# A change to a kernel

A Trainium2 kernel in Tile. Each change is traced through the code before it is run; then its result is given, and at the end why.

## The inputs

From the reference program:

~~~python
D_MODEL = 1024
BATCH = 1
SEQ = 256
DEPTH = 1
HEAD_DIM = 64
N_HEADS_MOBA = 8
N_HEADS_SB = 8
MOBA_WIDTH = N_HEADS_MOBA * HEAD_DIM
SB_WIDTH = N_HEADS_SB * HEAD_DIM
N_BRANCHES = 2
IN_WIDTH = 3 * MOBA_WIDTH + 3 * SB_WIDTH + N_BRANCHES * D_MODEL
MOBA_BLOCK = 256
MOBA_TOPK = 3
MOBA_Q_CHUNK = 16
SB_Q_BLOCK = 128
D_FF = 2816
CONV_WIDTH = 3
REL_BUCKETS = 32
REL_MAX_DIST = 128
NORM_EPS = 1e-6
NEG_INF = -1e30
DEPTH_2 = 2
GRID_W = 64
CTX_LEN = 256
EPS = 1e-6
A_WIDTH = D_MODEL // 2
A_CONV_W = 31
B_GROUPS = 4
B_WIDTH = D_MODEL // 2
B_GROUP_DIM = B_WIDTH // B_GROUPS
C_WIDTH = D_MODEL // 2
C_CONV_W = 3
N_Q_HEADS = (D_MODEL // 2) // HEAD_DIM
N_KV_HEADS = max(N_Q_HEADS // 4, 1)
Q_GROUP = N_Q_HEADS // N_KV_HEADS
ATT_WIDTH = N_Q_HEADS * HEAD_DIM
KV_WIDTH = N_KV_HEADS * HEAD_DIM
WINDOW = 128
BLOCK = 128
ROPE_BASE = 10000.0
NEG_INF_2 = -1e30
EVEN_IN = 3 * A_WIDTH + 2 * B_WIDTH
EVEN_MIX = A_WIDTH + B_WIDTH
ODD_MIX = C_WIDTH + ATT_WIDTH
def setup_inputs(seed=0):
    out = dict(first_inputs(seed))
    for name, value in second_inputs(seed + 1).items():
        if name != "x":
            out[name + "_2"] = value
    return out
def setup_inputs(seed=0):
    import zlib
    import numpy as np
    out = dict(_drawn_inputs(seed))
    spreads = {}
    factors = {'b_conv': 4.628,
     'ctx_2': 16.248,
     'c_ctx_2': 7.575,
     'e_norm_2': 8.0,
     'e_b_mod_2': 5.238,
     'e_a_conv_b_2': 8.0,
     'e_a_ln_g_2': 8.0,
     'e_a_ln_b_2': 8.0,
     'e_a_pw_b_2': 8.0,
     'o_norm_2': 7.673,
     'o_b_mod_2': 3.637,
     'o_sink_2': 8.0,
     'final_norm_2': 8.43}
    for name, (base, spread) in spreads.items():
        noise = np.random.default_rng([zlib.crc32(name.encode()), seed]).standard_normal(out[name].shape)
        drawn = base * np.exp(spread * noise) if base else spread * noise
        out[name] = __import__('jax').numpy.asarray(drawn.astype(out[name].dtype))
    for name, factor in factors.items():
        out[name] = (out[name] * factor).astype(out[name].dtype)
    return out
~~~

## The kernel

This version passes the check below. Parts that the changes do not touch are left out, as marked.

~~~python
import math
from contextlib import ExitStack, nullcontext
import numpy as np
import concourse.bass as bass
import concourse.tile as tile
from concourse import mybir
from concourse._compat import with_exitstack
F = mybir.dt.float32
R = mybir.dt.float32r
AF = mybir.ActivationFunctionType
ALU = mybir.AluOpType
PSUM = bass.MemoryType.PSUM
DRAM = bass.MemoryType.DRAM
T = 256
D = 1024
DFF = 2816
KW = {"schedule_with_timeline_sim": True}
NEG = -1e30
EPS = 1e-6
BIG = 13
def _bucket(n):
    n_f = np.maximum(n, 16).astype(np.float32)
    large = 16 + (np.log(n_f / np.float32(16)) / np.float32(math.log(8.0)) * np.float32(16)).astype(np.int32)
    return np.where(n < 16, n, np.minimum(large, 31))
def shape_constants():
    f = np.float32
    p = np.arange(128)
    eye = np.eye(128, dtype=f)
    tri = (p[:, None] >= p[None, :]).astype(f)
    ones = np.ones((128, 128), f)
    swap = np.zeros((128, 128), f)
    swap[p, p ^ 16] = 1.0
    stick = np.where(p[:, None] < p[None, :], 0.0, NEG).astype(f)
# ... lines 34 to 38 left out
    sel[:, 4] = 1.0 / (32 * D)
    sel[:, 5] = 1.0 / (32 * 512)
    k_0 = np.concatenate([eye, sel, ones], axis=1).astype(f)
    k_a = np.concatenate([tri, swap, stick, z, stick], axis=1).astype(f)
    i = np.arange(384)
    n = 255 - i
    hot = np.zeros((32, 384), f)
    hot[_bucket(np.maximum(n, 0)), i] = (n >= 0).astype(f)
    pad = np.where(n >= 0, 0.0, NEG).astype(f)
    k_b = np.concatenate([hot, np.repeat(pad[None], 32, 0)], axis=1).astype(f)
    t = np.arange(T)
    ang = 2.0 * np.pi * ((t[:, None] * t[None, :]) % T) / T
    cs = np.concatenate([np.cos(ang), np.sin(ang)], axis=1) / 16.0
    k_c = cs.reshape(2, 128, 512).transpose(1, 0, 2).reshape(128, 1024).astype(f)
    ang = 2.0 * np.pi * ((p[:, None] * p[None, :]) % 128) / 128
    k_d = (np.concatenate([np.cos(ang), -np.sin(ang)], axis=1) / math.sqrt(128.0)).astype(f)
    inv = np.power(f(10000.0), -np.arange(16, dtype=f) / f(16))
    pos = np.stack([t // 64, t % 64]).astype(f)
    d = p % 64
    a = pos[d // 32] * inv[d % 16][:, None]
    sgn = np.where((d % 32) < 16, -1.0, 1.0).astype(f)[:, None]
    k_e = np.concatenate([np.cos(a), np.sin(a) * sgn], axis=1).astype(f)
    m1 = np.where(p[None, :] >= p[:, None], 0.0, NEG).astype(f)
    m0 = np.where(p[None, :] <= p[:, None], 0.0, NEG).astype(f)
    k_f = np.concatenate([m1, z, z, z, m0, z, z], axis=1).astype(f)
    return {"k_0": k_0, "k_a": k_a, "k_b": k_b, "k_c": k_c, "k_d": k_d, "k_e": k_e, "k_f": k_f}
class Parts:
    def __init__(self, hi, lo, per):
        self.hi, self.lo, self.per = hi, lo, per
    def h(self, k):
        return self.hi[k // self.per][:, k % self.per]
    def l(self, k):
        return self.lo[k // self.per][:, k % self.per]
    def hs(self, k, n):
        return self.hi[k // self.per][:, k % self.per : k % self.per + n]
    def ls(self, k, n):
        return self.lo[k // self.per][:, k % self.per : k % self.per + n]
@with_exitstack
def whole(ctx: ExitStack, tc: tile.TileContext, I, out):
    nc = tc.nc
    V, S, PE, G, Q = nc.vector, nc.scalar, nc.tensor, nc.gpsimd, nc.sync
    cp = ctx.enter_context(tc.tile_pool(name="cp", bufs=1))
    wp = ctx.enter_context(tc.tile_pool(name="wp", bufs=4))
    bp = ctx.enter_context(tc.tile_pool(name="bp", bufs=BIG))
    xp = ctx.enter_context(tc.tile_pool(name="xp", bufs=4))
    tp = ctx.enter_context(tc.tile_pool(name="tp", bufs=6))
    up = ctx.enter_context(tc.tile_pool(name="up", bufs=2))
    sp = ctx.enter_context(tc.tile_pool(name="sp", bufs=8))
    mm = ctx.enter_context(tc.tile_pool(name="mm", bufs=3, space=PSUM))
    at = ctx.enter_context(tc.tile_pool(name="at", bufs=4, space=PSUM))
    sm = ctx.enter_context(tc.tile_pool(name="sm", bufs=1, space=PSUM))
    dp = ctx.enter_context(tc.tile_pool(name="dp", bufs=1, space=DRAM))
    uid = [0]
    def nm(s):
        uid[0] += 1
        return f"{s}_{uid[0]}"
    def big(shape, dt=F, s="b"):
        return bp.tile(shape, dt, tag="b4", name=nm(s))
    def tmp(shape, dt=F, s="t"):
        return tp.tile(shape, dt, tag="t2", name=nm(s))
    def tmp3(shape, s="t3", dt=F):
        return tp.tile(shape, dt, tag="t3", name=nm(s), bufs=4)
    def tmpw(shape, s):
        return tp.tile(shape, F, tag="ws", name=nm(s), bufs=3)
    def small(n, s="s"):
        return sp.tile([128, n], F, tag=f"s{n}", name=nm(s))
    wide = [False, 0]
    def bank(s="ps"):
        if wide[0]:
            wide[1] += 1
            if wide[1] % 2:
                return abank(s)
        return mm.tile([128, 512], F, tag="mm", name=nm(s))
    def abank(s="pa"):
        return at.tile([128, 512], F, tag="at", name=nm(s))
    def two(ap):
        return ap.rearrange("p (a b) -> p a b", a=2)
    def blocks(ap):
        return ap.rearrange("p a (b c) -> p (a b) c", c=128)
    def reverse(ap):
        return blocks(ap)[:, :, ::-1]
    pos = {}
    vT = {}
    def r128(ap):
        return ap.rearrange("(n p) -> n p", p=128)
    def vrows(tl, specs, key, q=None):
        r = 0
        for name, ap in specs:
            n = ap.shape[0]
            (q or G).dma_start(tl[r : r + n, :], ap)
            pos[name] = (key, r)
            r += n
        return r
    def vtrans(key, tl, n):
        ps = abank()
        PE.transpose(ps[:, :n], tl[:n, :], eye[:n, :n])
        o = cp.tile([128, n], F, tag=f"vT{key}", name=f"vT{key}")
        V.tensor_copy(o, ps[:, :n])
        vT[key] = o
    def col(name, i, n=1):
        k, r = pos[name]
        return vT[k][:, r + i : r + i + n]
    k0 = cp.tile([128, 262], F, tag="k0", name="k0")
    eye, sel, ones = k0[:, 0:128], k0[:, 128:134], k0[:, 134:262]
    c_rows = tmp([8, 128], s="cr")
    Q.dma_start(c_rows, r128(I["c"][0]))
    Q.dma_start(k0, I["k_0"])
    def tokens(src, s):
        t = [big([128, D], s=s) for _ in range(2)]
        for a in range(2):
            Q.dma_start(t[a], src[0, 128 * a : 128 * a + 128, :])
        return t
    x_in = tokens(I["x"], "xin")
    last, newest = [None], [None]
    def load(src, nk, ncol):
        raw = wp.tile([128, 2048], F, tag="raw", name=nm("raw"))
        v = raw[:, : nk * ncol].rearrange("p (k c) -> p k c", k=nk)
        Q.dma_start(v, src.rearrange("(k p) c -> p k c", p=128))
        return v
    def split(v, k, c, after=None):
        h = wp.tile([128, k, c], R, tag="wh", name=nm("wh"))
        l = wp.tile([128, k, c], R, tag="wl", name=nm("wl"))
        S.copy(h, v)
        with tc.issue_after(after) if after else nullcontext():
            last[0] = V.tensor_tensor(l, v, h.bitcast(F), op=ALU.subtract).ins
        return h, l
    def split_to(src, hv, lv):
        S.copy(hv, src)
        V.tensor_tensor(lv, src, hv.bitcast(F), op=ALU.subtract)
    def parts(k, s, new=big):
        nt = -(-k // 4)
        return Parts([new([128, 4, 256], R, s + "h") for _ in range(nt)],
                     [new([128, 4, 256], R, s + "l") for _ in range(nt)], 4)
    def stream(s):
        return parts(8, s, lambda shape, dt, s: xp.tile(shape, dt, tag="x", name=nm(s)))
    cz1 = cp.tile([128, 8, 32], F, tag="cz1", name="cz1")
    cz2 = cp.tile([128, 8, 32], F, tag="cz2", name="cz2")
    G.memset(cz1, 0.0)
    G.memset(cz2, 0.0)
    nhalf = cp.tile([128, 4], F, tag="nhalf", name="nhalf")
    G.memset(nhalf, -0.5)
    def silu_cols(cols_ap, n, dsts):
        th = small(n, "th")
        S.activation(th, cols_ap, AF.Tanh, scale=0.5)
        V.scalar_tensor_tensor(th, th, 1.0, cols_ap, op0=ALU.add, op1=ALU.mult)
        for i, d in enumerate(dsts):
            V.tensor_scalar(d, th[:, 8 * i : 8 * i + 8], 0.5, None, op0=ALU.mult)
    ps = abank()
# ... lines 187 to 189 left out
    pending = []
    def flush():
        while pending:
            pending.pop(0)()
    def mod_done(dst, cps, kind, bname, g, i0, n):
        bc = col(bname, i0, n)
        if kind == "sc":
            V.scalar_tensor_tensor(dst, cps, 1.0, bc, op0=ALU.add, op1=ALU.add)
            V.tensor_tensor(dst, dst, col(g, i0 % 8, n), op=ALU.mult)
        else:
            V.tensor_tensor(dst, cps, bc, op=ALU.add)
            if kind == "half":
                V.tensor_scalar(dst, dst, 0.5, None, op0=ALU.mult)
    wa, we, wo = I["w_ada"][0], I["e_w_mod_2"][0], I["o_w_mod_2"][0]
    todo = []
    for w, cz, off, b, kind, g, outs in (
# ... lines 206 to 215 left out
        ts = [cp.tile([128, 8], F, tag=nm("mc"), name=nm("mc")) for _ in outs]
# ... lines 217 to 220 left out
    def mod_products(cz, raws, early=False):
        ps = sm.tile([128, 512], F, tag="sm", name=nm("psm"))
        for k in range(4):
            for q in range(4):
                kk = 4 * (q % 2) + k
                PE.matmul(ps[32 * q : 32 * q + 32, 0:128], cz[:, kk, :], raws[q // 2][:, kk, :],
                          start=k == 0, stop=k == 3, tile_position=(0, 32 * q))
        ms = tmp([128, 128], s="msb")
        (V.tensor_copy if early else S.copy)(ms, ps[:, 0:128])
        return ms
    def mod_load():
        spec = todo.pop(0)
        o0 = spec[2] + 256 * spec[3]
        loaded.append((spec, load(spec[0][:, o0 : o0 + 256], 8, 256)))
    def mod_mul():
        (w, cz, off, i, b, kind, g, outs, ts), raw = loaded.pop(0)
        ms = mod_products(cz, [raw[:, :, 0:128], raw[:, :, 128:256]])
        def finish():
            pc = abank("pmc")
            PE.matmul(pc[:, 0:4], ms, sel[:, 0:4], start=True, stop=True)
            cps = pc[:, 0:4].rearrange("p (q s) -> p q s", s=2)
            for j, o in enumerate(outs):
                mod_done(ts[j][:, 2 * i : 2 * i + 2], cps[:, :, j], kind, b, g, off // 128 + 2 * i, 2)
                if i == 3:
                    cols[o] = ts[j]
        pending.append(finish)
    def fill(n, limit=99):
        for _ in range(n):
            flush()
            if loaded:
                mod_mul()
            if todo and n_todo - len(todo) < limit:
                mod_load()
    def need(name):
        flush()
        while name not in cols:
            fill(1)
            flush()
    def transposed(xin, xT):
        for k2 in range(4):
            ps = abank()
            for j in range(2):
                for a in range(2):
                    k = 2 * k2 + j
                    PE.transpose(ps[:, 256 * j + 128 * a : 256 * j + 128 * a + 128],
                                 xin[a][:, 128 * k : 128 * k + 128], eye)
            if k2 % 2:
                S.copy(xT[:, 2 * k2 : 2 * k2 + 2, :], two(ps))
            else:
                V.tensor_copy(xT[:, 2 * k2 : 2 * k2 + 2, :], two(ps))
    def rstd_tokens(xin):
        ss = small(2, "ss")
        for a in range(2):
            junk = big([128, D], s="junk")
            S.activation(junk, xin[a], AF.Square, accum_out=ss[:, a : a + 1])
        V.tensor_scalar(ss, ss, 1.0 / D, EPS, op0=ALU.mult, op1=ALU.add)
        r = small(2, "rstd")
        G.tensor_tensor(r, ss, nhalf[:, 0:2], op=ALU.pow)
        return r
    class Sums:
        def __init__(self, n, m=1):
            self.ps = abank()
            self.n, self.m = n, m
            self.i = [0] * m
            self.late = []
        def later(self, sl, w=0):
            self.late.append((sl, w))
        def catch_up(self):
            for sl, w in self.late:
                self.add(sl, w)
            self.late = []
        def add(self, sl, w=0):
            i = self.i[w]
            g = i % 4
            PE.matmul(self.ps[32 * g : 32 * g + 32, 256 * w : 256 * w + 256], ones[:, 0:32], sl,
                      start=w == 0 and i < 4, stop=i >= self.n - 4, tile_position=(0, 32 * g),
                      skip_group_check=True)
            self.i[w] += 1
        def result(self, s):
            self.catch_up()
            w = 256 * self.m
            part = tmp([128, 512], s="part")
            S.copy(part[:, :w], self.ps[:, :w])
            ps = abank()
            for t in range(2 * self.m):
                PE.matmul(ps[:, t : t + 1], part[:, 128 * t : 128 * t + 128], sel[:, s : s + 1],
                          start=t == 0, stop=True, skip_group_check=True)
            return ps[:, 0 : 2 * self.m]
    def plain_squares(c, xT, sums):
        sq = tmp([128, 256], s="sq")
        S.activation(sq, xT[:, c], AF.Square)
        sums.later(sq)
    def rstd_of(mean_sq, n=2):
        ve = small(n, "ve")
        V.tensor_scalar(ve, mean_sq, EPS, None, op0=ALU.add)
        r = small(n, "rstd")
        G.tensor_tensor(r, ve, nhalf[:, 0:n], op=ALU.pow)
        return r
    def spread(r):
        ps = abank()
        dg = tmp([128, 2, 128], s="dg")
        V.tensor_tensor(dg, eye[:, None, :].to_broadcast([128, 2, 128]), r[:, :, None].to_broadcast([128, 2, 128]),
                        op=ALU.mult)
        PE.matmul(ps[:, 0:256], ones, dg.rearrange("p a b -> p (a b)"), start=True, stop=True)
        return ps[:, 0:256]
    def modulated(xT, rb, A, B, X, ks=range(8)):
        for k in ks:
            u = tmp([128, 256], s="um")
            V.scalar_tensor_tensor(u, xT[:, k], A[:, k : k + 1], rb, op0=ALU.mult, op1=ALU.mult)
            S.activation(X.h(k), u, AF.Identity, bias=B[:, k : k + 1])
            newest[0] = V.scalar_tensor_tensor(X.l(k), u, B[:, k : k + 1], X.h(k).bitcast(F), op0=ALU.add,
                                               op1=ALU.subtract).ins
    def mac_b(dst, h, l, c, X, k, kk, first, last):
        wh, wl = h[:, kk, c : c + 128], l[:, kk, c : c + 128]
        PE.matmul(dst, wh, X.h(k), start=first, stop=False, skip_group_check=True)
        PE.matmul(dst, wh, X.l(k), start=False, stop=False, skip_group_check=True)
        PE.matmul(dst, wl, X.h(k), start=False, stop=last, skip_group_check=True)
    def proj_b(src, nk, Xs, evac, hook=None):
        ncol = src.shape[1]
        wid = min(512 if nk == 4 else 256, ncol)
        kc = min(nk, 8)
        ns = len(Xs)
        for c in range(0, ncol, wid):
            raws = [(k0_, min(kc, nk - k0_)) for k0_ in range(0, nk, kc)]
            pss = None
            for k0_, kn in raws:
                rv = load(src[128 * k0_ : 128 * (k0_ + kn), c : c + wid], kn, wid)
                per = min(1024 // kc, wid)
                if pss is None:
                    pss = [bank() for _ in range(wid // 128 * ns // 2)]
                for s0 in range(0, wid, per):
                    h, l = split(rv[:, :, s0 : s0 + per], kn, per)
                    for j in range(per // 128):
                        ct = s0 // 128 + j
                        for kk in range(kn):
                            k = k0_ + kk
                            for i, X in enumerate(Xs):
                                u = ct * ns + i
                                dst = pss[u // 2][:, 256 * (u % 2) : 256 * (u % 2) + 256]
                                mac_b(dst, h, l, 128 * j, X, k, kk, k == 0 and u % 2 == 0, k == nk - 1)
                        if k0_ + kn == nk and (ns == 2 or ct % 2 == 1):
                            evac(c // 128 + ct, pss[(ct * ns + ns - 1) // 2])
                if hook:
                    hook()
    def proj_a(src, Xs, evac, hook=None):
        pss = [bank() for _ in range(2)] + [abank() for _ in range(2 * len(Xs) - 2)]
        for c in range(2):
            raw = load(src[512 * c : 512 * c + 512, :], 4, 512)
            for s in range(2):
                h, l = split(raw[:, 2 * s : 2 * s + 2, :], 2, 512)
                for kk in range(2):
                    mac_a(pss, Xs, h[:, kk], l[:, kk], 4 * c + 2 * s + kk)
            if hook:
                hook()
        for i, p in enumerate(pss):
            evac(i, p)
    def mac_a(pss, Xs, wh, wl, k):
        for i, p in enumerate(pss):
            X, t0 = Xs[i // 2], 128 * (i % 2)
            xh, xl = X.h(k)[:, t0 : t0 + 128], X.l(k)[:, t0 : t0 + 128]
            PE.matmul(p, xh, wh, start=k == 0, stop=False)
            PE.matmul(p, xl, wh, start=False, stop=False)
            PE.matmul(p, xh, wl, start=False, stop=k == 7)
    xT = cp.tile([128, 8, 256], F, tag="xT", name="xT")
    X = stream("xm")
    A_m = cp.tile([128, 8], F, tag="A_m", name="A_m")
    B_m = cp.tile([128, 8], F, tag="B_m", name="B_m")
    win = I["w_in"][0]
    v0, v1 = tmp([128, 128], s="v0"), tmp([128, 128], s="v1")
    def ada_load(k):
        res = []
        for i in range(2):
            t = tmp3([128, 8, 128], "ada")
            c0 = 1024 * i + 128 * k
            Q.dma_start(t, wa[:, c0 : c0 + 128].rearrange("(k p) c -> p k c", p=128))
            res.append(t)
        return res
    def ada_use(k, ms):
        ps = abank()
        PE.matmul(ps[:, 0:4], ms, sel[:, 0:4], start=True, stop=True)
        mod_done(B_m[:, k : k + 1], ps[:, 0:1], "sh", "b_ada", None, k, 1)
        mod_done(A_m[:, k : k + 1], ps[:, 2:3], "sc", "b_ada", "g_mix", 8 + k, 1)
        modulated(xT, rb, A_m, B_m, X, [k])
    def win_load(k):
        r0, r1 = 128 * k, 128 * (k + 1)
        return load(win[r0:r1, 0:1024], 1, 1024), load(win[r0:r1, 1024:1536], 1, 512)
    def win_qk(k):
        h, l = hl[k][0]
        for ct in range(8):
            mac_b(acc_q[ct // 2][:, 256 * (ct % 2) : 256 * (ct % 2) + 256], h, l, 128 * ct, X, k, 0,
                  k == 0 and ct % 2 == 0, k == 7)
            if k == 7 and ct % 2 == 1:
                o, i = (qa if ct < 4 else ka_)[:, ct % 4 - 1 : ct % 4 + 1, :], two(acc_q[ct // 2])
                if ct < 4:
                    V.tensor_scalar(reverse(o), blocks(i), 0.125, None, op0=ALU.mult)
                else:
                    V.tensor_copy(o, i)
    def win_v(k):
        h, l = hl[k][1]
        mac_a(acc_v, [X], h[:, 0], l[:, 0], k)
    nb = vrows(v0, [("b_ada", r128(I["b_ada"][0])), ("g_mix", r128(I["g_mix"][0]))], 0, Q)
    n1 = vrows(v1, [
        ("c2", r128(I["c_2"][0])), ("cx", r128(I["c_ctx_2"])),
        ("g_ffn", r128(I["g_ffn"][0])), ("e_norm", r128(I["e_norm_2"][0])), ("o_norm", r128(I["o_norm_2"][0])),
        ("e_b", r128(I["e_b_mod_2"][0])), ("g_final", r128(I["g_final"])),
    ], 5)
    ada, wins, ms, hl = {}, {}, {}, {}
    def split_win(k, after=None):
        v, w = wins[k]
        hl[k] = split(v, 1, 1024, after), split(w, 1, 512, after)
    ada[0] = ada_load(0)
    wins[0] = win_load(0)
# ... lines 433 to 437 left out
    ms[0] = mod_products(cz1, ada[0], True)
    V.tensor_copy(rb, rbp)
    ada_use(0, ms[0])
    split_win(0, newest[0])
    acc_q = [bank() for _ in range(3)] + [abank()]
    acc_v = [abank() for _ in range(2)]
    for i in range(8):
        if i == 7:
            va = big([128, 2, 512], s="va")
            qa = big([128, 4, 256], s="qa")
            ka_ = big([128, 4, 256], s="ka")
        if i + 1 < 8:
            ada[i + 1] = ada_load(i + 1)
            wins[i + 1] = win_load(i + 1)
            ms[i + 1] = mod_products(cz1, ada[i + 1])
        win_qk(i)
        if i + 1 < 8:
            ada_use(i + 1, ms[i + 1])
            split_win(i + 1)
        win_v(i)
        if i == 3:
            ka = cp.tile([128, 640], F, tag="ka", name="ka")
            Q.dma_start(ka, I["k_a"])
            tri, swap, stick = ka[:, 0:128], ka[:, 128:256], ka[:, 256:640]
            kb = big([32, 768], s="kb")
            Q.dma_start(kb, I["k_b"])
            rl = sp.tile([8, 32], F, tag="rl", name="rl", bufs=1)
            Q.dma_start(rl, I["rel_bias"])
            ps = abank()
            PE.transpose(ps[:32, :8], rl, eye[:8, :8])
            rlT = sp.tile([32, 8], F, tag="rlT", name="rlT", bufs=1)
            V.tensor_copy(rlT, ps[:32, :8])
            ps = abank()
            PE.matmul(ps[:8, :384], rlT, kb[:, 0:384], start=True, stop=True)
            bz = tmp([8, 384], s="bz")
            V.tensor_tensor(bz, ps[:8, :384], kb[:8, 384:768], op=ALU.add)
            dr = dp.tile([8, 384], F, tag="dr", name="dr")
            Q.dma_start(dr, bz)
        if i == 5:
            hk = [big([128, 4, 256], s="hk") for _ in range(2)]
            for j in range(2):
                Q.dma_start(hk[j], bass.AP(tensor=dr.tensor, offset=dr.offset + 4 * 384 * j,
                                           ap=[[1, 128], [384, 4], [1, 256]]))
        if i == 1:
            vtrans(5, v1, n1)
            silu_cols(vT[5][:, 0:16], 16, [cz2[:, :, 0], cz2[:, :, 1]])
    for i in range(2):
        S.copy(va[:, i], acc_v[i])
    cT = cp.tile([128, 8, 256], F, tag="cT", name="cT")
    c_in = tokens(I["ctx_2"], "cin")
    rbc = cp.tile([128, 256], F, tag="rbc", name="rbc")
    def qk_proj(c0, scale, s, n):
        o = big([128, 4, 256], s=s)
        def ev(ct, ps):
            V.tensor_scalar(o[:, ct - 1 : ct + 1, :], two(ps), scale, None, op0=ALU.mult)
        proj_b(win[:, c0 : c0 + 512], 8, [X], ev, hook=lambda: (run(moba, 1), fill(n, 8)))
        return o
    def pv_pair(hp, v, pT, X_o, rev=False):
        ps = abank()
        for j in range(2):
            hc = 128 * hp + 64 * j
            PE.matmul(ps[64 * j : 64 * j + 64, 0:256], v[:, 0, hc : hc + 64], pT[:, j, 0:256],
                      start=True, stop=False, tile_position=(0, 64 * j), skip_group_check=True)
        for j in range(2):
            hc = 128 * hp + 64 * j
            PE.matmul(ps[64 * j : 64 * j + 64, 128:256], v[:, 1, hc : hc + 64], pT[:, j, 256:384],
                      start=False, stop=True, tile_position=(0, 64 * j), skip_group_check=True)
        src, h, l = ps[:, None, 0:256], X_o.hs(hp, 1), X_o.ls(hp, 1)
        split_to(*((reverse(src), blocks(h), blocks(l)) if rev else (src, h, l)))
    XA = parts(4, "oa")
    def moba_1(hp):
        qp = [abank(), abank()]
        for j in range(2):
# ... lines 511 to 533 left out
    def moba_2(hp, s):
        pT = tmp3([128, 2, 384], "pT")
        for j in range(2):
            ps = abank()
            b0 = 384 * j
            for d in (0, 128, 256):
                PE.transpose(ps[:, d : d + 128], s[:, b0 + d : b0 + d + 128], eye)
            S.copy(pT[:, j], ps[:, 0:384])
        pv_pair(hp, va, pT, XA, True)
    def steps(n, *stages):
        vals = [None] * n
        for i in range(n + len(stages) - 1):
            for d, f in enumerate(stages):
                if 0 <= i - d < n:
                    vals[i - d] = f(i - d, vals[i - d]) if d else f(i - d)
            yield
    def run(gen, n=999):
        for _ in range(n):
            if next(gen, 1) == 1:
                return
    def paced(gen, n):
        with tc.issue_after(last[0]):
            run(gen, n)
    moba = steps(4, moba_1, moba_2)
    run(moba, 1)
    qb = qk_proj(1536, 0.125, "qb", 1)
    transposed(c_in, cT)
    sums = Sums(8)
    for k in range(8):
        plain_squares(k, cT, sums)
    S.copy(rbc, spread(rstd_of(sums.result(4))))
    kb_ = qk_proj(2048, 1.0, "kb", 2)
    run(moba)
    vb = big([128, 2, 512], s="vb")
    proj_a(win[:, 2560:3072], [X], lambda i, ps: S.copy(vb[:, i], ps), hook=lambda: fill(2, 8))
    XB = parts(4, "ob")
    def stick_1(hp):
        zs = tmp3([128, 2, 384], "zs")
        for j in range(2):
            ps = abank()
            qh = qb[64 * j : 64 * j + 64, hp, :]
            kh = kb_[64 * j : 64 * j + 64, hp, :]
            PE.matmul(ps[:, 0:256], kh[:, 0:128], qh, start=True, stop=True, skip_group_check=True)
            PE.matmul(ps[:, 256:384], kh[:, 128:256], qh[:, 128:256], start=False, stop=True, skip_group_check=True)
            V.tensor_tensor(zs[:, j], ps[:, 0:384], stick, op=ALU.add)
        l = tmp3([128, 2, 384], "lg")
        S.activation(l, zs, AF.Abs)
        S.activation(l, l, AF.Exp, scale=-1.0)
        S.activation(l, l, AF.Ln, bias=1.0)
        V.scalar_tensor_tensor(l, zs, 0.0, l, op0=ALU.max, op1=ALU.add)
        return zs, l
    def stick_2(hp, zl):
        zs, l = zl
        for j in range(2):
            ps = abank()
            PE.matmul(ps[:, 0:256], tri, l[:, j, 0:256], start=True, stop=False, skip_group_check=True)
            PE.matmul(ps[:, 128:256], ones, l[:, j, 256:384], start=False, stop=True, skip_group_check=True)
            PE.matmul(ps[:, 256:384], tri, l[:, j, 256:384], start=False, stop=True, skip_group_check=True)
            V.tensor_tensor(zs[:, j], zs[:, j], ps[:, 0:384], op=ALU.subtract)
        S.activation(zs, zs, AF.Exp)
        return zs
    def stick_3(hp, zs):
        pv_pair(hp, vb, zs, XB)
    def put(key, specs):
        tl = tmp([128, 128], s="vr")
        vtrans(key, tl, vrows(tl, specs, key))
# ... lines 600 to 607 left out
    V.tensor_scalar(vT[4], vT[4], 0.5, None, op0=ALU.mult)
    need("sc_ec")
    XC = parts(8, "xc")
    modulated(cT, rbc, cols["sc_ec"], cols["sh_ec"], XC)
    ewin = I["e_w_in_2"][0]
    valc = big([128, 4, 256], s="valc")
    def ev_valc(ct, ps):
        V.tensor_copy(valc[:, ct - 1 : ct + 1, :], two(ps))
    tc.keep_in_program_order(S.preload_act_table_set("natural_log_exp_and_others"))
    sticks = steps(4, stick_1, stick_2, stick_3)
    run(sticks, 1)
    proj_b(ewin[:, 0:512], 8, [XC], ev_valc, hook=lambda: (run(sticks, 2), fill(2, 12)))
    run(sticks)
    def conv_glu(X, U, val, i, hook=None):
        c0 = 2 * i
        G.memset(U[:, c0 : c0 + 2, 0:15], 0.0)
        G.memset(U[:, c0 : c0 + 2, 271:286], 0.0)
        def ev(ct, ps):
            ct += c0
            t = tmp([128, 2, 256], s="ag")
            S.activation(t, two(ps), AF.Tanh, scale=0.5)
            V.scalar_tensor_tensor(U[:, ct - 1 : ct + 1, 15:271], t, 1.0, val[:, ct - 1 : ct + 1, :],
                                   op0=ALU.add, op1=ALU.mult)
        proj_b(ewin[:, 512 + 256 * i : 768 + 256 * i], 8, [X], ev, hook=hook)
    def conv_taps(U, cv, cs=range(4)):
        for c in cs:
            acc = cv[:, c]
            V.tensor_scalar(acc, U[:, c, 0:256], col("a_w", c), col("a_b", c), op0=ALU.mult, op1=ALU.add)
            yield
            for t in range(1, 31):
                V.scalar_tensor_tensor(acc, U[:, c, t : t + 256], col("a_w", 4 * t + c), acc,
                                       op0=ALU.mult, op1=ALU.add)
                yield
    def layer_norm(cv, LU):
        ps = abank()
# ... lines 643 to 646 left out
        sums = Sums(4)
# ... lines 648 to 661 left out
    XM = parts(8, "mix")
    Uc = up.tile([128, 4, 286], F, tag="u", name="Uc")
# ... lines 664 to 667 left out
        c0 = 256 * cg
        def tanh_to(t):
            return lambda ct, ps: S.activation(t, two(ps), AF.Tanh, scale=0.5)
        def ev_a(ct, ps):
            V.scalar_tensor_tensor(m, ta, 1.0, two(ps), op0=ALU.add, op1=ALU.mult)
        def ev_b(ct, ps):
            V.scalar_tensor_tensor(tb, tb, 1.0, two(ps), op0=ALU.add, op1=ALU.mult)
            V.tensor_tensor(tb, tb, m, op=ALU.add)
            split_to(tb, XM.hs(2 * cg, 2), XM.ls(2 * cg, 2))
# ... lines 677 to 685 left out
    need("gt_m")
    def residual(xT, gate, sums, squares):
        def ev(ct, ps):
            sums.catch_up()
            for j in range(2):
                c = ct - 1 + j
                V.scalar_tensor_tensor(xT[:, c], ps[:, 256 * j : 256 * j + 256], gate[:, c : c + 1], xT[:, c],
                                       op0=ALU.mult, op1=ALU.add)
                squares(c, xT, sums)
        return ev
    sums = Sums(8)
    proj_b(I["w_out"][0], 8, [XM], residual(xT, cols["gt_m"], sums, plain_squares), hook=lambda: fill(1, 20))
    need("sc_f")
    X = stream("xf")
# ... lines 700 to 703 left out
    XH = parts(22, "hf")
    wup = I["w_up"][0]
    def conv3(c0, ps, dst):
        for j in range(2):
            c = c0 + j
            p = ps[:, 256 * j : 256 * j + 256]
            S.activation(dst[:, j], p, AF.Identity, scale=col("w_c2", c), bias=col("b_conv", c))
            V.scalar_tensor_tensor(dst[:, j, 1:], p[:, :-1], col("w_c1", c), dst[:, j, 1:],
                                   op0=ALU.mult, op1=ALU.add)
            V.scalar_tensor_tensor(dst[:, j, 2:], p[:, :-2], col("w_c0", c), dst[:, j, 2:],
                                   op0=ALU.mult, op1=ALU.add)
    def up_pair(i):
        val = tmp([128, 2, 256], s="val")
        def ev_gt(ct, ps):
            gt = tmp([128, 2, 256], s="gate")
            conv3(22 + 2 * i, ps, gt)
            S.activation(gt, gt, AF.Gelu_apprx_tanh)
            V.tensor_tensor(gt, gt, val, op=ALU.mult)
            split_to(gt, XH.hs(2 * i, 2), XH.ls(2 * i, 2))
        proj_b(wup[:, 256 * i : 256 * i + 256], 8, [X], lambda ct, ps: conv3(2 * i, ps, val))
        proj_b(wup[:, DFF + 256 * i : DFF + 256 * i + 256], 8, [X], ev_gt, hook=lambda: (paced(ctaps, 1), fill(1, 26)))
# ... lines 725 to 727 left out
    sums = Sums(8, 2)
    def both_squares(c, xT, sums):
        sq = tmp([128, 2, 256], s="sq")
        S.activation(sq[:, 0], xT[:, c], AF.Square)
        S.activation(sq[:, 1], xT[:, c], AF.Square, scale=col("g_final", c))
        for w in range(2):
            sums.later(sq[:, w], w)
# ... lines 735 to 742 left out
    Ag = cp.tile([128, 8], F, tag="Ag", name="Ag")
    V.tensor_tensor(Ag, cols["sc_e"], col("g_final", 0, 8), op=ALU.mult)
    X = stream("xe")
    rb2 = spread(r12[:, 2:4])
    modulated(xT, rb2, Ag, cols["sh_e"], X)
    LC = parts(4, "lc")
# ... lines 749 to 762 left out
        ps = abank()
# ... lines 764 to 769 left out
    Ux = up.tile([128, 4, 286], F, tag="u", name="Ux")
# ... lines 771 to 774 left out
    XC = parts(8, "xc")
    modulated(cT, rbc, cols["sc_ec"], cols["sh_ec"], XC)
    cvx = big([128, 4, 256], s="cvx")
    xtaps = conv_taps(Ux, cvx)
    def silu_gate(c0):
        sg = [big([128, 2, 512], s="sg") for _ in range(2)]
        def ev(ct, ps):
            o = sg[ct // 2][:, ct % 2]
            S.activation(o, ps, AF.Silu)
        proj_b(ewin[:, c0 : c0 + 512], 8, [X, XC], ev, hook=lambda: (paced(xtaps, 14), fill(1, 36)))
        return sg
# ... lines 786 to 791 left out
    YC, Y = (Parts([None, big([128, 4, 256], R, s + "h")], [None, big([128, 4, 256], R, s + "l")], 4)
# ... lines 793 to 797 left out
        ps = bank()
# ... lines 799 to 809 left out
    def fourier_2(i, v):
# ... lines 811 to 821 left out
        if g % 2:
            P = (Y, YC)[s]
# ... lines 824 to 827 left out
    def own(P, s):
        P.hi[0], P.lo[0] = big([128, 4, 256], R, s + "h"), big([128, 4, 256], R, s + "l")
    def pointwise(L, P, s):
        def ev(ct, ps):
            t = tmp([128, 2, 256], s="ya")
            for j in range(2):
                c = ct - 1 + j
                V.scalar_tensor_tensor(t[:, j], ps[:, 256 * j : 256 * j + 256], col("pw_b", c),
                                       sga[c // 2][:, c % 2, 256 * s : 256 * s + 256], op0=ALU.add, op1=ALU.mult)
            split_to(t, P.hs(ct - 1, 2), P.ls(ct - 1, 2))
        proj_b(I["e_a_pw_w_2"][0], 4, [L], ev)
# ... lines 839 to 844 left out
    LX = parts(4, "lx")
# ... lines 846 to 851 left out
    XK = parts(8, "xk")
    modulated(cT, spread(rstd_of(sums_c.result(4))), cols["sc_oc"], cols["sh_oc"], XK)
    sums_x = Sums(8)
    proj_b(I["e_w_out_2"][0], 8, [Y], residual(xT, cols["gt_e"], sums_x, plain_squares), hook=lambda: fill(1, 38))
    XO = stream("xo")
    modulated(xT, spread(rstd_of(sums_x.result(4))), cols["sc_o"], cols["sh_o"], XO)
    win = I["o_w_in_2"][0]
    rope = big([128, 512], s="rope")
    Q.dma_start(rope, I["k_e"])
    msk = big([128, 896], s="msk")
    Q.dma_start(msk, I["k_f"])
    sink = small(8, "sink")
    so = I["o_sink_2"]
    Q.dma_start(sink, bass.AP(tensor=so.tensor, offset=so.offset, ap=[[0, 128], [1, 8]]))
    def roped(raw, dst, n):
        ps = abank()
        w = n * 256
        PE.matmul(ps[:, :w], swap, raw, start=True, stop=True)
        cs = rope[:, None, 0:256].to_broadcast([128, n, 256])
        sn = rope[:, None, 256:512].to_broadcast([128, n, 256])
        t = tmp([128, n, 256], s="rt")
        V.tensor_tensor(t, ps[:, :w].rearrange("p (a b) -> p a b", a=n), sn, op=ALU.mult)
        V.tensor_tensor(dst, raw.rearrange("p (a b) -> p a b", a=n), cs, op=ALU.mult)
        V.tensor_tensor(dst, dst, t, op=ALU.add)
    def proj_perm(c0, evac):
        ps = None
        raws = [load(win[512 * half : 512 * half + 512, c0 : c0 + 512], 4, 512) for half in range(2)]
        for t in range(4):
            h = wp.tile([128, 8, 128], R, tag="wh", name=nm("wh"))
            l = wp.tile([128, 8, 128], R, tag="wl", name=nm("wl"))
# ... lines 882 to 903 left out
        ps = abank()
# ... lines 905 to 913 left out
    def ev_q(t, ps):
        raw = tmp([128, 512], s="qr")
        S.activation(raw, ps, AF.Copy, scale=0.125)
        roped(raw, qT[:, t - 1 : t + 1, :], 2)
# ... lines 918 to 923 left out
        ps = abank()
# ... lines 925 to 929 left out
        V.tensor_tensor_reduce(out=s, in0=ps, in1=mk, op0=ALU.add, op1=ALU.max, accum_out=m,
                               scale=1.0, scalar=-3e38)
        V.tensor_scalar(m, m, sink[:, h : h + 1], -1.0, op0=ALU.max, op1=ALU.mult)
        den, es = small(1, "wd"), small(1, "we")
        S.activation(s, s, AF.Exp, bias=m, accum_out=den)
        S.activation(es, sink[:, h : h + 1], AF.Exp, bias=m)
        V.tensor_tensor(den, den, es, op=ALU.add)
        V.reciprocal(den, den)
        V.tensor_scalar(s, s, den, None, op0=ALU.mult)
# ... lines 939 to 950 left out
        ps = abank()
# ... lines 952 to 960 left out
    def ev_cx(ct, ps):
        pc = up.tile([128, 2, 258], F, tag="u", name=nm("pc"))
        G.memset(pc[:, :, 0:1], 0.0)
        G.memset(pc[:, :, 257:258], 0.0)
        V.tensor_tensor(pc[:, :, 1:257], two(ps), ccs[:, ct - 1 : ct + 1, :], op=ALU.mult)
        for c in (ct - 1, ct):
            o, pv = cw[:, c], pc[:, c % 2]
            V.tensor_scalar(o, pv[:, 0:256], col("c_w", c), None, op0=ALU.mult)
            for t in (1, 2):
                V.scalar_tensor_tensor(o, pv[:, t : t + 256], col("c_w", 4 * t + c), o, op0=ALU.mult, op1=ALU.add)
    proj_b(win[:, 1024:1536], 8, [XO], ev_cx)
    def ev_cb(ct, ps):
        o = cw[:, ct - 1 : ct + 1, :]
        V.tensor_tensor(o, o, two(ps), op=ALU.mult)
    proj_b(win[:, 0:512], 8, [XO], ev_cb)
    Z = parts(8, "z")
    def ev_cg(ct, ps):
        t = tmp([128, 2, 256], s="cg")
        S.activation(t, two(ps), AF.Silu)
        V.tensor_tensor(t, t, cw[:, ct - 1 : ct + 1, :], op=ALU.mult)
        split_to(t, Z.hs(ct - 1, 2), Z.ls(ct - 1, 2))
    proj_b(win[:, 1536:2048], 8, [XO], ev_cg)
    def ev_ag(t, ps):
        s = tmp([128, 2, 256], s="sag")
        S.activation(s, two(ps), AF.Silu)
        V.tensor_tensor(s, s, att[:, t - 1 : t + 1, :], op=ALU.mult)
        split_to(s, Z.hs(3 + t, 2), Z.ls(3 + t, 2))
    proj_perm(2816, ev_ag)
    wout = I["o_w_out_2"][0]
    sums = Sums(8)
    gate = cols["gt_o"]
    ys = [[None, None], [None, None]]
    def turn(ct):
        f = ct // 4
        for a in range(2):
            if ct % 4 == 0:
                ys[f][a] = abank()
            PE.transpose(ys[f][a][:, 128 * (ct % 4) : 128 * (ct % 4) + 128], xT[:, ct, 128 * a : 128 * a + 128], eye)
        if ct == 3:
            for a in range(2):
                t = tmp([128, 512], s="y0")
                S.copy(t, ys[0][a])
                ys[0][a] = t
    for c in range(0, D, 256):
        raw = wp.tile([128, 8, 256], F, tag="raw", name=nm("raw"))
        Q.dma_start(raw[:, 0:4, :], wout[0:512, c : c + 256].rearrange("(k p) c -> p k c", p=128))
        for g in range(2):
            Q.dma_start(raw[64 * g : 64 * g + 64, 4:8, :],
                        wout[512 + 256 * g : 768 + 256 * g, c : c + 256].rearrange("(t d) c -> d t c", d=64))
        ps = bank()
# ... lines 1011 to 1032 left out
_INS = [
# ... lines 1034 to 1039 left out
def kernel(**inputs):
# ... lines 1041 to 1048 left out
    for n, a in given.items():
        arrays[f"in_{n}"] = a
        aps[n] = nc.dram_tensor(f"in_{n}", a.shape, _mybir.dt.from_np(a.dtype), kind="ExternalInput").ap()
    out = nc.dram_tensor("out_0_dram", (1, T, D), _mybir.dt.float32, kind="ExternalOutput").ap()
# ... lines 1053 to 1057 left out
~~~

## The check

Each version is built for the chip and then run in the instruction-level simulator with its race detector on. The run must end, and the outputs must be finite and agree with the reference within bounds. A version can fail by a data race, a semaphore race, a deadlock, NaN or inf, wrong values, a read of memory that it has not written, or a refusal by the build. The simulator fills memory that was never written with NaN and refuses most reads of bytes that still belong to an earlier tile. Tile gives a tile its slot at its first write; tiles of one tag take their slots in the order in which the code first writes them, while other ready work may be reordered; a deadlock over slots is found when the kernel is built.

## Change 1, to the kernel above

~~~diff
--- before.py
+++ after.py
@@ -18,6 +18,7 @@
 NEG = -1e30
 EPS = 1e-6
 BIG = 13
+RLD, REL, HK = 2, 4, 5
 def _bucket(n):
     n_f = np.maximum(n, 16).astype(np.float32)
     large = 16 + (np.log(n_f / np.float32(16)) / np.float32(math.log(8.0)) * np.float32(16)).astype(np.int32)
@@ -39,7 +40,7 @@
     sel[:, 4] = 1.0 / (32 * D)
     sel[:, 5] = 1.0 / (32 * 512)
     k_0 = np.concatenate([eye, sel, ones], axis=1).astype(f)
-    k_a = np.concatenate([tri, swap, stick, z, stick], axis=1).astype(f)
+    k_a = np.concatenate([tri, stick, z, stick], axis=1).astype(f)
     i = np.arange(384)
     n = 255 - i
     hot = np.zeros((32, 384), f)
@@ -57,7 +58,7 @@
     d = p % 64
     a = pos[d // 32] * inv[d % 16][:, None]
     sgn = np.where((d % 32) < 16, -1.0, 1.0).astype(f)[:, None]
-    k_e = np.concatenate([np.cos(a), np.sin(a) * sgn], axis=1).astype(f)
+    k_e = np.concatenate([np.cos(a), np.sin(a) * sgn, swap], axis=1).astype(f)
     m1 = np.where(p[None, :] >= p[:, None], 0.0, NEG).astype(f)
     m0 = np.where(p[None, :] <= p[:, None], 0.0, NEG).astype(f)
     k_f = np.concatenate([m1, z, z, z, m0, z, z], axis=1).astype(f)
@@ -101,7 +102,7 @@
     def tmpw(shape, s):
         return tp.tile(shape, F, tag="ws", name=nm(s), bufs=3)
     def small(n, s="s"):
-        return sp.tile([128, n], F, tag=f"s{n}", name=nm(s))
+        return sp.tile([128, n], F, tag=f"s{n}", name=nm(s), bufs=8 if n < 8 else 2)
     wide = [False, 0]
     def bank(s="ps"):
         if wide[0]:
@@ -151,7 +152,7 @@
     x_in = tokens(I["x"], "xin")
     last, newest = [None], [None]
     def load(src, nk, ncol):
-        raw = wp.tile([128, 2048], F, tag="raw", name=nm("raw"))
+        raw = wp.tile([128, 2048], F, tag="raw", name=nm("raw"), bufs=5)
         v = raw[:, : nk * ncol].rearrange("p (k c) -> p k c", k=nk)
         Q.dma_start(v, src.rearrange("(k p) c -> p k c", p=128))
         return v
@@ -335,7 +336,11 @@
         PE.matmul(dst, wh, X.h(k), start=first, stop=False, skip_group_check=True)
         PE.matmul(dst, wh, X.l(k), start=False, stop=False, skip_group_check=True)
         PE.matmul(dst, wl, X.h(k), start=False, stop=last, skip_group_check=True)
-    def proj_b(src, nk, Xs, evac, hook=None):
+    def run(gen, n=9999):
+        for _ in range(n):
+            if next(gen, 1) == 1:
+                return
+    def gen_b(src, nk, Xs, evac, hook=None):
         ncol = src.shape[1]
         wid = min(512 if nk == 4 else 256, ncol)
         kc = min(nk, 8)
@@ -358,11 +363,16 @@
                                 u = ct * ns + i
                                 dst = pss[u // 2][:, 256 * (u % 2) : 256 * (u % 2) + 256]
                                 mac_b(dst, h, l, 128 * j, X, k, kk, k == 0 and u % 2 == 0, k == nk - 1)
+                            if kk < kn - 1:
+                                yield
                         if k0_ + kn == nk and (ns == 2 or ct % 2 == 1):
                             evac(c // 128 + ct, pss[(ct * ns + ns - 1) // 2])
+                        yield
                 if hook:
                     hook()
-    def proj_a(src, Xs, evac, hook=None):
+    def proj_b(*a, **kw):
+        run(gen_b(*a, **kw))
+    def gen_a(src, Xs, evac, hook=None):
         pss = [bank() for _ in range(2)] + [abank() for _ in range(2 * len(Xs) - 2)]
         for c in range(2):
             raw = load(src[512 * c : 512 * c + 512, :], 4, 512)
@@ -370,10 +380,19 @@
                 h, l = split(raw[:, 2 * s : 2 * s + 2, :], 2, 512)
                 for kk in range(2):
                     mac_a(pss, Xs, h[:, kk], l[:, kk], 4 * c + 2 * s + kk)
+                    yield
             if hook:
                 hook()
         for i, p in enumerate(pss):
             evac(i, p)
+    def proj_a(*a, **kw):
+        run(gen_a(*a, **kw))
+    def weave(gen, *acts):
+        for n, *fs in acts:
+            run(gen, n)
+            for f in fs:
+                f()
+        run(gen)
     def mac_a(pss, Xs, wh, wl, k):
         for i, p in enumerate(pss):
             X, t0 = Xs[i // 2], 128 * (i % 2)
@@ -406,9 +425,14 @@
         return load(win[r0:r1, 0:1024], 1, 1024), load(win[r0:r1, 1024:1536], 1, 512)
     def win_qk(k):
         h, l = hl[k][0]
+        dst = [acc_q[ct // 2][:, 256 * (ct % 2) : 256 * (ct % 2) + 256] for ct in range(8)]
         for ct in range(8):
-            mac_b(acc_q[ct // 2][:, 256 * (ct % 2) : 256 * (ct % 2) + 256], h, l, 128 * ct, X, k, 0,
-                  k == 0 and ct % 2 == 0, k == 7)
+            w = h[:, 0, 128 * ct : 128 * ct + 128]
+            PE.matmul(dst[ct], w, X.h(k), start=k == 0 and ct % 2 == 0, stop=False, skip_group_check=True)
+            PE.matmul(dst[ct], w, X.l(k), start=False, stop=False, skip_group_check=True)
+        for ct in range(8):
+            PE.matmul(dst[ct], l[:, 0, 128 * ct : 128 * ct + 128], X.h(k), start=False, stop=k == 7,
+                      skip_group_check=True)
             if k == 7 and ct % 2 == 1:
                 o, i = (qa if ct < 4 else ka_)[:, ct % 4 - 1 : ct % 4 + 1, :], two(acc_q[ct // 2])
                 if ct < 4:
@@ -441,57 +465,62 @@
     split_win(0, newest[0])
     acc_q = [bank() for _ in range(3)] + [abank()]
     acc_v = [abank() for _ in range(2)]
-    for i in range(8):
-        if i == 7:
-            va = big([128, 2, 512], s="va")
-            qa = big([128, 4, 256], s="qa")
-            ka_ = big([128, 4, 256], s="ka")
-        if i + 1 < 8:
-            ada[i + 1] = ada_load(i + 1)
-            wins[i + 1] = win_load(i + 1)
-            ms[i + 1] = mod_products(cz1, ada[i + 1])
-        win_qk(i)
-        if i + 1 < 8:
-            ada_use(i + 1, ms[i + 1])
-            split_win(i + 1)
-        win_v(i)
-        if i == 3:
-            ka = cp.tile([128, 640], F, tag="ka", name="ka")
-            Q.dma_start(ka, I["k_a"])
-            tri, swap, stick = ka[:, 0:128], ka[:, 128:256], ka[:, 256:640]
-            kb = big([32, 768], s="kb")
-            Q.dma_start(kb, I["k_b"])
-            rl = sp.tile([8, 32], F, tag="rl", name="rl", bufs=1)
-            Q.dma_start(rl, I["rel_bias"])
-            ps = abank()
-            PE.transpose(ps[:32, :8], rl, eye[:8, :8])
-            rlT = sp.tile([32, 8], F, tag="rlT", name="rlT", bufs=1)
-            V.tensor_copy(rlT, ps[:32, :8])
-            ps = abank()
-            PE.matmul(ps[:8, :384], rlT, kb[:, 0:384], start=True, stop=True)
-            bz = tmp([8, 384], s="bz")
-            V.tensor_tensor(bz, ps[:8, :384], kb[:8, 384:768], op=ALU.add)
-            dr = dp.tile([8, 384], F, tag="dr", name="dr")
-            Q.dma_start(dr, bz)
-        if i == 5:
-            hk = [big([128, 4, 256], s="hk") for _ in range(2)]
-            for j in range(2):
-                Q.dma_start(hk[j], bass.AP(tensor=dr.tensor, offset=dr.offset + 4 * 384 * j,
-                                           ap=[[1, 128], [384, 4], [1, 256]]))
-        if i == 1:
-            vtrans(5, v1, n1)
-            silu_cols(vT[5][:, 0:16], 16, [cz2[:, :, 0], cz2[:, :, 1]])
+    with tc.manual_schedule(engines={PE.engine}):
+        for i in range(8):
+            if i == 7:
+                va = big([128, 2, 512], s="va")
+                qa = big([128, 4, 256], s="qa")
+                ka_ = big([128, 4, 256], s="ka")
+            if i + 1 < 8:
+                ada[i + 1] = ada_load(i + 1)
+                wins[i + 1] = win_load(i + 1)
+            if i == 0:
+                win_qk(0)
+            if i + 1 < 8:
+                ms[i + 1] = mod_products(cz1, ada[i + 1])
+            if i:
+                win_qk(i)
+            if i + 1 < 8:
+                ada_use(i + 1, ms[i + 1])
+                split_win(i + 1, newest[0])
+            win_v(i)
+            if i == RLD:
+                ka = tmpw([128, 512], "kap")
+                Q.dma_start(ka, I["k_a"])
+                tri, stick = ka[:, 0:128], ka[:, 128:512]
+                kb = big([32, 768], s="kb")
+                Q.dma_start(kb, I["k_b"])
+                rl = tmp([8, 32], s="rl")
+                Q.dma_start(rl, I["rel_bias"])
+            if i == REL:
+                ps = abank()
+                PE.transpose(ps[:32, :8], rl, eye[:8, :8])
+                rlT = tmp([32, 8], s="rlT")
+                V.tensor_copy(rlT, ps[:32, :8])
+                ps = abank()
+                PE.matmul(ps[:8, :384], rlT, kb[:, 0:384], start=True, stop=True)
+                bz = tmp([8, 384], s="bz")
+                V.tensor_tensor(bz, ps[:8, :384], kb[:8, 384:768], op=ALU.add)
+                dr = dp.tile([8, 384], F, tag="dr", name="dr")
+                Q.dma_start(dr, bz)
+            if i == HK:
+                hk = [big([128, 4, 256], s="hk") for _ in range(2)]
+                for j in range(2):
+                    Q.dma_start(hk[j], bass.AP(tensor=dr.tensor, offset=dr.offset + 4 * 384 * j,
+                                               ap=[[1, 128], [384, 4], [1, 256]]))
+            if i == 1:
+                vtrans(5, v1, n1)
+                silu_cols(vT[5][:, 0:16], 16, [cz2[:, :, 0], cz2[:, :, 1]])
     for i in range(2):
         S.copy(va[:, i], acc_v[i])
     cT = cp.tile([128, 8, 256], F, tag="cT", name="cT")
     c_in = tokens(I["ctx_2"], "cin")
     rbc = cp.tile([128, 256], F, tag="rbc", name="rbc")
-    def qk_proj(c0, scale, s, n):
+    def qk_proj(c0, scale, s):
         o = big([128, 4, 256], s=s)
         def ev(ct, ps):
             V.tensor_scalar(o[:, ct - 1 : ct + 1, :], two(ps), scale, None, op0=ALU.mult)
-        proj_b(win[:, c0 : c0 + 512], 8, [X], ev, hook=lambda: (run(moba, 1), fill(n, 8)))
-        return o
+        return o, gen_b(win[:, c0 : c0 + 512], 8, [X], ev)
     def pv_pair(hp, v, pT, X_o, rev=False):
         ps = abank()
         for j in range(2):
@@ -539,6 +568,8 @@
             for d in (0, 128, 256):
                 PE.transpose(ps[:, d : d + 128], s[:, b0 + d : b0 + d + 128], eye)
             S.copy(pT[:, j], ps[:, 0:384])
+        return pT
+    def moba_3(hp, pT):
         pv_pair(hp, va, pT, XA, True)
     def steps(n, *stages):
         vals = [None] * n
@@ -547,25 +578,36 @@
                 if 0 <= i - d < n:
                     vals[i - d] = f(i - d, vals[i - d]) if d else f(i - d)
             yield
-    def run(gen, n=999):
-        for _ in range(n):
-            if next(gen, 1) == 1:
-                return
     def paced(gen, n):
         with tc.issue_after(last[0]):
             run(gen, n)
-    moba = steps(4, moba_1, moba_2)
-    run(moba, 1)
-    qb = qk_proj(1536, 0.125, "qb", 1)
-    transposed(c_in, cT)
-    sums = Sums(8)
-    for k in range(8):
-        plain_squares(k, cT, sums)
-    S.copy(rbc, spread(rstd_of(sums.result(4))))
-    kb_ = qk_proj(2048, 1.0, "kb", 2)
-    run(moba)
+    def stages(*fs):
+        vals = {}
+        def at(d, i):
+            def f():
+                vals[i] = fs[d](i, vals[i]) if d else fs[d](i)
+            return f
+        return [lambda i, d=d: at(d, i) for d in range(len(fs))]
+    m1, m2, m3 = stages(moba_1, moba_2, moba_3)
+    f1 = lambda: fill(1, 8)
+    pe = {PE.engine}
+    with tc.manual_schedule(engines=pe):
+        m1(0)()
+        m1(1)()
+        f1()
+        qb, g = qk_proj(1536, 0.125, "qb")
+        weave(g, (4, f1), (6, m2(0)), (3, f1), (1, m3(0), m1(2)), (5, f1), (2, m2(1)), (4, m3(1), m1(3)), (3, f1))
+        transposed(c_in, cT)
+        sums = Sums(8)
+        def squares(k):
+            sums.catch_up()
+            for j in range(4):
+                plain_squares(k + j, cT, sums)
+        kb_, g = qk_proj(2048, 1.0, "kb")
+        squares(0)
+        weave(g, (2, f1, m2(2)), (2, lambda: squares(4)), (2, m3(2)), (1, sums.catch_up), (3, f1), (1, lambda: S.copy(rbc, spread(rstd_of(sums.result(4))))),
+              (4, f1, m2(3)), (4, m3(3)), (3, f1), (4, flush))
     vb = big([128, 2, 512], s="vb")
-    proj_a(win[:, 2560:3072], [X], lambda i, ps: S.copy(vb[:, i], ps), hook=lambda: fill(2, 8))
     XB = parts(4, "ob")
     def stick_1(hp):
         zs = tmp3([128, 2, 384], "zs")
@@ -614,10 +656,14 @@
     def ev_valc(ct, ps):
         V.tensor_copy(valc[:, ct - 1 : ct + 1, :], two(ps))
     tc.keep_in_program_order(S.preload_act_table_set("natural_log_exp_and_others"))
-    sticks = steps(4, stick_1, stick_2, stick_3)
-    run(sticks, 1)
-    proj_b(ewin[:, 0:512], 8, [XC], ev_valc, hook=lambda: (run(sticks, 2), fill(2, 12)))
-    run(sticks)
+    s1, s2, s3 = stages(stick_1, stick_2, stick_3)
+    f2 = lambda: fill(1, 12)
+    with tc.manual_schedule(engines=pe):
+        s1(0)()
+        weave(gen_a(win[:, 2560:3072], [X], lambda i, ps: S.copy(vb[:, i], ps)),
+              (2, s1(1)), (2, f2), (1, s2(0)), (2, s2(1)))
+        weave(gen_b(ewin[:, 0:512], 8, [XC], ev_valc),
+              (2, s3(0), s1(2)), (4, s3(1), s1(3)), (4, f2), (4, s2(2)), (4, s2(3)), (4, s3(2)), (4, f2), (3, s3(3)))
     def conv_glu(X, U, val, i, hook=None):
         c0 = 2 * i
         G.memset(U[:, c0 : c0 + 2, 0:15], 0.0)
@@ -856,13 +902,14 @@
     XO = stream("xo")
     modulated(xT, spread(rstd_of(sums_x.result(4))), cols["sc_o"], cols["sh_o"], XO)
     win = I["o_w_in_2"][0]
-    rope = big([128, 512], s="rope")
+    rope = big([128, 640], s="rope")
     Q.dma_start(rope, I["k_e"])
     msk = big([128, 896], s="msk")
     Q.dma_start(msk, I["k_f"])
     sink = small(8, "sink")
     so = I["o_sink_2"]
     Q.dma_start(sink, bass.AP(tensor=so.tensor, offset=so.offset, ap=[[0, 128], [1, 8]]))
+    swap = rope[:, 512:640]
     def roped(raw, dst, n):
         ps = abank()
         w = n * 256
@@ -1002,7 +1049,7 @@
                 S.copy(t, ys[0][a])
                 ys[0][a] = t
     for c in range(0, D, 256):
-        raw = wp.tile([128, 8, 256], F, tag="raw", name=nm("raw"))
+        raw = wp.tile([128, 8, 256], F, tag="raw", name=nm("raw"), bufs=5)
         Q.dma_start(raw[:, 0:4, :], wout[0:512, c : c + 256].rearrange("(k p) c -> p k c", p=128))
         for g in range(2):
             Q.dma_start(raw[64 * g : 64 * g + 64, 4:8, :],
~~~

### Trace

1. The hunks in diff order.
 - `RLD, REL, HK = 2, 4, 5`: loop trip numbers.
 - `k_a` loses `swap`; `k_e` gains it.
 - `small`: 2 slots for n >= 8. Tag `raw`: 5 slots at both sites.
 - `run` moves up. `proj_b` and `proj_a` become generators `gen_b` and `gen_a`, and `weave` is new.
 - `win_qk`: low-part products move to a second loop.
 - The window loop runs under `manual_schedule` for PE; `ka` moves to tag `ws`, `rl` and `rlT` to `t2`.
 - moba splits into three stages, with squares and the `qb`/`kb_` projections woven in.
 - `proj_a` for `vb` moves into the stick phase.
 - `rope` grows to 640 columns and holds `swap`.

2. Constants. The old slice `256:640` took three 128-wide blocks, so `z` is 128 wide. The new `k_a` is 128 + 384 = 512, and `tri, stick = ka[:, 0:128], ka[:, 128:512]` fits it exactly. `k_e` is 256 + 256 + 128 = 640, and `rope = big([128, 640], s="rope")` takes 2560 bytes of a 4096-byte `b4` slot. The printed user of `swap` is `roped`. `swap = rope[:, 512:640]` is assigned, and the DMA into `rope` issued, before `roped` is defined. The old binding is gone, but no printed read comes earlier.

3. Space. `raw` adds 8192 bytes per partition. `ka` gives back 2560 and the small tiles roughly 700, so growth is about 5 KiB. Visible sums after the change: `b4` 53248, `raw` 40960, `wh` and `wl` 32768, `x` 16384, `t2` 12288, `t3` 16384, `u` 9152, together 181184. Visible `cp` (`xT`, `cT`, `k0`, `cz1`, `cz2`, `rbc`) is about 20.5 KB; the vector columns, `small` tiles and modulation tiles are partly unseen, perhaps 3.5 KB. Tag `ws` is 6144 if its widest tile is 512 columns, 9216 if 768; the printed `tmpw` call is 512 wide and the others are left out. The first gives about 211.5 KB against the roughly 212992 bytes that the Trainium skill's SBUF page leaves usable; the second would exceed it. The total cannot be formed, so a refusal stays open as a risk, not a finding.

4. `win_qk`, PSUM bits. Each bank holds ct pairs. At k=0, ct=0 starts and clears the bank's bits; ct=1 has `start=False`, finds clear bits and overwrites. ct=2 starts in another bank. The second loop adds with no start. The Trainium skill's PSUM page states this rule. At k=7 evacuation happens at odd ct, after both columns' low products, so the sums are complete. `dst` is computed before either loop.

5. PE order in the window loop. Could program order on PE block on a slot? `at` has four banks: `acc_q[3]` and two `acc_v` stay held, leaving one. `ada_use` writes one, VectorE reads it, and it is released. At REL=4 the transpose bank is read by `V.tensor_copy(rlT, ...)` before the second `abank()`. `vtrans` at i=1 is the same. `sm` is freed by the copy into `ms`. Tag `wh` has four slots: `hl[0]` and `hl[1]` fill them, and `hl[2]` is written at i=1 after `win_v(0)` has been issued. `split_win(i + 1, newest[0])` orders after a VectorE instruction traced just before it. At i=7 nothing new is loaded. No cycle appears.

6. `rl` occupies a `t2` slot from i=2 until the transpose at i=4; `v1` has been consumed at i=1. `ms` and `u` rotate through what is left of the six. `kb` is written at i=2 and read at i=4. `dr` is written by DMA at 4 and `hk` reads it at 5. The Trainium skill's DMA page says a queue does not order these, so a completion wait is needed. The read names `dr.tensor`, the tile's own tensor, and Tile derives dependencies from access history, so the read follows the write whatever the distance in trips.

7. `ka` in `ws`. It lives until `stick_2(3)`. Does anything starve? Slots come from a free pool, so `ka` leaves two. If `moba_1` takes one per hp, m1(0) and m1(1) fill them; m2(0) reads s0 before m1(2), m2(1) before m1(3). Peak is three. The allocation in `moba_1` is left out.

8. Generators. `gen_b` for 512 columns yields 8 per 128 columns, 32 in all; the `weave` counts are 28 and 26, then `run(gen)` finishes. `gen_a` yields 8 against 7. The ewin weave sums to 30 of 32. Every action runs. Each `gen_b` bank is its own `mm` tile, so interleaved PE work touches other banks and cannot clear its bits. `gen_a` holds two of three `mm` banks until `evac`.

9. Squares. `squares(0)` fills four `t2` slots; `f1` adds one `ms`, five of six. `squares(4)` first calls `catch_up`, issuing four PE adds that free those slots, then writes four more. The explicit `sums.catch_up` consumes them, and `result` finds none late. Indices 0 to 3 start on four different quadrants and 4 to 7 stop. `rbc` is written before `modulated(cT, rbc, ...)`. The bound method is taken from the current `sums`.

10. Stick phase, `t3` with four slots. s1(0) and s1(1) take zs0, l0, zs1, l1. s2(0) and s2(1) release both l tiles. s3(0) releases zs0 before s1(2) takes two, giving three. s3(1) releases zs1 before s1(3) takes two, giving four. s2(2), s2(3), s3(2) and s3(3) drain. `pT` is gone by then. So PE order has room at its fullest point.

11. `vb`: `gen_a` finishes and copies `vb` before the second weave calls `s3(0)`, its first reader. Its input `X` is still the `xm` stream; `xf` comes later. In `b4` the live set is XA 2, qb, kb_, XC 4, vb, valc, XB 2, twelve of thirteen, apart from unseen lines.

12. Names. The inner `at` in `stages` is local, so `abank` still uses the pool. `vals[i]` passes m1 to m2 to m3, and `moba_2` now returns `pT`. `sink` is one `s8` tile with two slots. `fill` order stays a queue, and `need("sc_ec")` completes any shortfall.

13. Weighing. No printed line gives a race, a stale read or a wrong sum. The nearest faults are the SBUF total, which cannot be formed, and slot use inside the hidden `moba_1`. The riskiest new access is the four-slot `t3` peak under fixed PE order, closed by `s3(1)` preceding `s1(3)`. The forecast is a pass.

Verdict before the run: it passes the check (chance of passing: 79 in 100).

### Result

The version passed the check.

## Why change 1 passed

A near version deadlocked:

~~~text
DeadlockException: Deadlock detected!
Tile pc_1368_9184 (needed by I-9185, InstMemset from kernel.py::1007) is waiting for a slot of tag 'u' of pool 'up' (bufs=2); all of that tag's slots are held by Uc_1958, Ux_6032.
Tile sq_242_1215 (needed by I-1216, InstActivation from kernel.py::312) is waiting for a slot of tag 't2' of pool 'tp' (bufs=6); all of that tag's slots are held by sq_236_1203, sq_237_1205, sq_238_1207, sq_239_1209, sq_240_1211, sq_241_1213.
Tile wh_324_1633 (needed by I-1635, InstTensorCopy from kernel.py::162) is waiting for a slot of tag 'wh' of pool 'wp' (bufs=4); all of that tag's slots are held by wh_257_1294, wh_278_1413, wh_284_1473, wh_318_1603.
[cut]
~~~

From that version to this one:

~~~diff
--- before.py
+++ after.py
@@ -600,8 +600,11 @@
         transposed(c_in, cT)
         sums = Sums(8)
-        for k in range(8):
-            plain_squares(k, cT, sums)
+        def squares(k):
+            sums.catch_up()
+            for j in range(4):
+                plain_squares(k + j, cT, sums)
         kb_, g = qk_proj(2048, 1.0, "kb")
-        weave(g, (2, f1, m2(2)), (4, m3(2)), (3, f1), (1, lambda: S.copy(rbc, spread(rstd_of(sums.result(4))))),
+        squares(0)
+        weave(g, (2, f1, m2(2)), (2, lambda: squares(4)), (2, m3(2)), (1, sums.catch_up), (3, f1), (1, lambda: S.copy(rbc, spread(rstd_of(sums.result(4))))),
               (4, f1, m2(3)), (4, m3(3)), (3, f1), (4, flush))
     vb = big([128, 2, 512], s="vb")
~~~

The place where the near version broke is tag `t2`, six slots, in the block under `manual_schedule` for PE. `plain_squares` writes `sq` and only queues it: `sums.later(sq)`. Its slot is freed after the PE add that `catch_up` issues.

The near version queued all eight before `result`. Six `sq` tiles filled the tag; the message names them as holders, `sq_236_1203` to `sq_241_1213`, with `sq_242_1215` waiting. Their adds stood in PE program order behind the woven `kb_` products. The first `f1` among those products takes an `ms` tile from `t2` when `loaded` is not empty, and its first write comes after the seventh square. The next `f1` flushes the PE product that reads this `ms`, and that product stands before the adds of `result`, which closes the cycle. The wait of `wh_324_1633` fits a consequence: a stopped PE does not release the `wh` tiles that it has yet to read. The `pc` line is likely a later consequence.

This version writes four squares, and `squares(4)` begins with `sums.catch_up()`, so PE meets four adds before four more slots are asked for. The separate `sums.catch_up` drains the second four before the next `f1`. At most four `sq` are queued, plus one `ms`: five of six. The rule: a slot returns only when its holder's last access, here the last reader, has been issued and done.

On a chip. No chip run of this version is shown, and a pass in the simulator leaves that open.

The trace in hindsight. The forecast was right. Step 9 decided it: four queued squares and one `ms`, "five of six", with `catch_up` before the second four. The near version confirms that this was the live risk, though step 13 named the `t3` peak as riskiest instead. That is false as a ranking: the shown run broke on `t2`, and its visible lines do not name `t3`. Step 8 also miscounts the ewin weave: its numbers sum to 29 of 32, not 30, which is harmless because `run(gen)` finishes the rest.

Step 3's doubt about space is settled, since the build accepted the kernel. Step 7 rested on the left-out allocation in `moba_1`; the pass settles that no slot cycle arose there. Step 12's reliance on `need("sc_ec")` was not put to use: the nine `f1` calls and the last `flush` leave no shortfall.

To carry over. When one engine is fixed to program order, count for each tag the tiles whose last reader on that engine is deferred, and check that this reader is issued before more tiles than slots are written.
